# A change to a kernel

A Trainium2 kernel in raw Bass. Each change is traced through the code before it is run; then its result is given, and at the end why.

## The inputs

From the reference program:

~~~python
D_MODEL = 1024
BATCH = 1
SEQ = 512
DEPTH = 2
N_MEM = 256
N_MIXERS = 2
N_GLA = (DEPTH + 1) // 2
N_CONV = DEPTH // 2
GLA_HEADS = 4
GLA_DK = 128
GLA_DV = 256
GLA_QK = GLA_HEADS * GLA_DK
GLA_V = GLA_HEADS * GLA_DV
GLA_GATE_RANK = 16
GLA_GATE_NORM = 16.0
GLA_CHUNK = 64
CONV_CH = D_MODEL
CONV_WIDTH = 31
MEM_HEADS = 4
MEM_DH = 128
MEM_W = MEM_HEADS * MEM_DH
D_FF = 2816
ALPHA = (2 * DEPTH) ** 0.25
BETA = (8 * DEPTH) ** -0.25
LN_EPS = 1e-5
RMS_EPS = 1e-6
GLA_IN = 2 * GLA_QK + 2 * GLA_V + GLA_GATE_RANK + MEM_W
GLA_OUT_IN = GLA_V + MEM_W
CONV_IN = 2 * CONV_CH + MEM_W
CONV_OUT_IN = CONV_CH + MEM_W
kernel_name = "hybrid_gla_conformer_deepnorm_memory"
_drawn_inputs = setup_inputs
def setup_inputs(seed: int = 0) -> dict:
    key = jax.random.key(seed)
    ks = jax.random.split(key, 20)
    nrm = lambda k, shape, s: jax.random.normal(k, shape, jnp.float32) * s
    return {
        "x": nrm(ks[0], (BATCH, SEQ, D_MODEL), 1.0),
        "mem": nrm(ks[1], (BATCH, N_MEM, D_MODEL), 1.0),
        "ln_g": 1.0 + nrm(ks[2], (DEPTH, 3, D_MODEL), 0.01),
        "ln_b": nrm(ks[3], (DEPTH, 3, D_MODEL), 0.01),
        "ffn1_w_gu": nrm(ks[4], (DEPTH, D_MODEL, 2 * D_FF), D_MODEL ** -0.5),
        "ffn1_w_down": nrm(ks[5], (DEPTH, D_FF, D_MODEL), BETA * D_FF ** -0.5),
        "ffn2_w_gu": nrm(ks[6], (DEPTH, D_MODEL, 2 * D_FF), D_MODEL ** -0.5),
        "ffn2_w_down": nrm(ks[7], (DEPTH, D_FF, D_MODEL), BETA * D_FF ** -0.5),
        "mem_w_kv": nrm(ks[8], (DEPTH, D_MODEL, 2 * MEM_W), D_MODEL ** -0.5),
        "gla_w_in": nrm(ks[9], (N_GLA, D_MODEL, GLA_IN), D_MODEL ** -0.5),
        "gla_w_gate2": nrm(ks[10], (N_GLA, GLA_GATE_RANK, GLA_QK), GLA_GATE_RANK ** -0.5),
        "gla_b_gate": nrm(ks[11], (N_GLA, GLA_QK), 0.01),
        "gla_g_onorm": 1.0 + nrm(ks[12], (N_GLA, GLA_DV), 0.01),
        "gla_w_out": nrm(ks[13], (N_GLA, GLA_OUT_IN, D_MODEL), BETA * GLA_OUT_IN ** -0.5),
        "conv_w_in": nrm(ks[14], (N_CONV, D_MODEL, CONV_IN), D_MODEL ** -0.5),
        "conv_w_dw": nrm(ks[15], (N_CONV, CONV_WIDTH, CONV_CH), CONV_WIDTH ** -0.5),
        "conv_b_dw": nrm(ks[16], (N_CONV, CONV_CH), 0.01),
        "conv_ln_g": 1.0 + nrm(ks[17], (N_CONV, CONV_CH), 0.01),
        "conv_ln_b": nrm(ks[18], (N_CONV, CONV_CH), 0.01),
        "conv_w_out": nrm(ks[19], (N_CONV, CONV_OUT_IN, D_MODEL), BETA * CONV_OUT_IN ** -0.5),
    }
def setup_inputs(seed=0):
    import zlib
    import numpy as np
    out = dict(_drawn_inputs(seed))
    spreads = {}
    factors = {'gla_w_gate2': 3.108,
     'gla_b_gate': 24.252,
     'gla_g_onorm': 55.629,
     'conv_b_dw': 8.0,
     'conv_ln_g': 53.668,
     'conv_ln_b': 54.165,
     'mem': 3.328,
     'mem_w_kv': 3.24}
    for name, (base, spread) in spreads.items():
        noise = np.random.default_rng([zlib.crc32(name.encode()), seed]).standard_normal(out[name].shape)
        drawn = base * np.exp(spread * noise) if base else spread * noise
        out[name] = __import__('jax').numpy.asarray(drawn.astype(out[name].dtype))
    for name, factor in factors.items():
        out[name] = (out[name] * factor).astype(out[name].dtype)
    return out
~~~

## The kernel

This version passes the check below. Parts that the changes do not touch are left out, as marked.

~~~python
from contextlib import ExitStack
import concourse.bass as bass
from concourse import mybir
ALU = mybir.AluOpType
ACT = mybir.ActivationFunctionType
F32 = mybir.dt.float32
F32R = mybir.dt.float32r
I32 = mybir.dt.int32
AX_X = mybir.AxisListType.X
P = 128
SEQ = 512
D = 1024
DK = D // P
# ... lines 14 to 16 left out
FF = 2816
FK = FF // P
# ... lines 19 to 29 left out
GATE_NORM = 16.0
# ... lines 31 to 34 left out
ROW_BDW = 2 * ROW_B
ROW_CG, ROW_CB = ROW_BDW + DK, ROW_BDW + 2 * DK
ROW_GATE = ROW_BDW + 3 * DK
ROW_ONORM = ROW_GATE + HEADS
ROWS = ROW_ONORM + 2
# ... lines 40 to 43 left out
CONV_N, CONV_OUT_N = 146, 160
DIAG_N = CONV_N + 10
N_CHUNKS = 206
DOWN_K = [6, 6, 6, 4]
A_K, B_K = 4, 8
# ... lines 49 to 51 left out
LN_GLA_OUT, LN_CONV, LN_CONV_OUT = 1, 4, 5
# ... lines 53 to 56 left out
def build(nc, a, out):
    kv_dram = nc.dram_tensor("kv_scratch", (DEPTH, P, 2048), F32, kind="Internal").ap()
    with ExitStack() as ctx:
# ... lines 60 to 69 left out
        xhi = sb("xhi", [P, DK, SEQ], F32R)
        xlo = sb("xlo", [P, DK, SEQ], F32R)
        u = sb("u", [P, DK, SEQ])
        raw = sb("raw", [P, 2, 8, 256])
        whi = sb("whi", [P, 2, 8, 256], F32R)
        wlo = sb("wlo", [P, 2, 8, 256], F32R)
# ... lines 76 to 81 left out
        diag_mean, diag_rstd = delta, rstd
        tiny = sb("tiny", [P, 72])
        mean_sq, sq_mean, var, rs = tiny[:, 0:8], tiny[:, 8:12], tiny[:, 12:16], tiny[:, 16:20]
        rms_v, rms_r, minus_half = tiny[:, 20:36], tiny[:, 36:52], tiny[:, 52:68]
        prm = sb("prm", [P, ROWS])
        w_dw = sb("w_dw", [P, DK * WIDTH])
        ident = sb("ident", [P, P])
# ... lines 89 to 102 left out
        _, states, att0 = views(
            ("q_k", [P, 8, SEQ], F32), ("states", [P, 2, 7, 256], F32), ("att0", [P, TB, P], F32))
        _, r_act, _, y_lo, y_hi = views(
# ... lines 106 to 124 left out
        bank = [ctx.enter_context(nc.psum_tensor(f"bank{i}", [P, SEQ], F32)) for i in range(8)]
# ... lines 126 to 128 left out
        hi_ready, lo_ready, w_used = sem("hi_ready"), sem("lo_ready"), sem("w_used")
# ... lines 130 to 137 left out
        shift_mm, shift_ready, stats_mm, stat_step, var_ready, rs_ready, mean_diag, rstd_diag, bcast_mm = (
            sem(n) for n in ("shift_mm", "shift_ready", "stats_mm", "stat_step", "var_ready",
                             "rs_ready", "mean_diag", "rstd_diag", "bcast_mm"))
        centred, normed, affine_done, x_hi_ready, x_ready = (
            sem(n) for n in ("centred", "normed", "affine_done", "x_hi_ready", "x_ready"))
# ... lines 143 to 155 left out
        conv_evac, glu_done, taps_done, conv_pad, tap_split, cin_hi_done, cin_done = (
            sem(n) for n in ("conv_evac", "glu_done", "taps_done", "conv_pad", "tap_split",
                             "cin_hi_done", "cin_done"))
# ... lines 159 to 161 left out
        def _(sp):
            def load(n, s, src, free=None):
                if not isinstance(n, int) or n >= 2:
                    sp.wait_ge(lo_ready, n - 1 if free is None else free)
# ... lines 166 to 219 left out
            sp.wait_ge(x_ready, 8 * (LN_FFN[0] + 2))
            sp.wait_ge(kv_stored, 64)
            sp.dma_start(kv_of[0], kv_dram[0]).then_inc(kv_loaded, 16)
            with sp.Fori(0, 6) as i:
# ... lines 224 to 230 left out
            with sp.Fori(0, 2) as i:
# ... lines 232 to 235 left out
            sp.wait_ge(x_ready, 8 * (LN_FFN[2] + 2))
# ... lines 237 to 241 left out
            out_proj(a["conv_w_out"][0], CONV_OUT_N, free=DIAG_N)
# ... lines 243 to 250 left out
        def _(pool):
            def split_lo(n, s, kc=8, width=256, after_dve=False):
                pool.wait_ge(hi_ready, n + 1)
                if after_dve:
                    pool.wait_ge(lo_ready, n)
                nc.gpsimd.tensor_tensor(wlo[:, s, 0:kc, 0:width], raw[:, s, 0:kc, 0:width],
                                        whi[:, s, 0:kc, 0:width].bitcast(F32), ALU.subtract).then_inc(lo_ready, 1)
            def lo_of_x(ln, lo, hi):
                if ln >= 0:
# ... lines 260 to 265 stand in the diff
                pool.wait_ge(var_ready, ln + 1)
                nc.gpsimd.tensor_tensor(rs, var, minus_half[:, 0:TB], ALU.pow).then_inc(rs_ready, 1)
            def ffn(f):
                n0 = FFN_N[f]
                split_lo(n0 + 2, 0, after_dve=True)
                split_lo(n0 + 3, 1)
                with pool.Fori(1, FK // 2 - 1) as i:
                    split_lo(n0 + 2 * i + 2, 0)
                    split_lo(n0 + 2 * i + 3, 1)
                down(n0 + FK)
            def down(n0):
                split_lo(n0, 0, 6)
                split_lo(n0 + 1, 1, 6)
                with pool.Fori(0, 3) as p:
# ... lines 280 to 284 left out
            nc.gpsimd.memset(ident[:, :], 0.0).then_inc(consts, 1)
            pool.wait_ge(consts, 2)
            nc.gpsimd.affine_select(out=ident[:, :], in_=ident[:, :], compare_op=ALU.not_equal, fill=1.0,
# ... lines 288 to 293 left out
            lo_of_x(-1, xlo, xhi)
# ... lines 295 to 299 left out
            lo_of_x(LN_FFN[0], xlo, xhi)
# ... lines 301 to 309 left out
            with pool.Fori(0, 5) as i:
# ... lines 311 to 316 left out
            with pool.Fori(0, 2) as q:
                for c in range(4):
                    split_lo(GLA_OUT_N + 4 * q + c, c % 2, (A_K, A_K, B_K, B_K)[c])
            split_lo(FFN_N[1], 0)
            lo_of_x(LN_GLA_OUT, xlo, xhi)
            ffn(1)
            split_lo(FFN_N[2], 0)
            lo_of_x(LN_FFN[1], xlo, xhi)
# ... lines 325 to 328 left out
            def glu(i, c_evac):
                pool.wait_ge(conv_evac, c_evac)
                for t in range(2):
                    nc.gpsimd.tensor_tensor(conv_in[:, 2 * i + t, PAD:PAD + SEQ], conv_in[:, 2 * i + t, PAD:PAD + SEQ],
                                            act_out[t], ALU.mult).then_inc(glu_done, 1)
# ... lines 334 to 349 left out
            def diag_lo(g):
                kc = TAPS_K[g]
                pool.wait_ge(hi_ready, DIAG_N + g + 1)
                taps = w_tap_lo[:, :].bitcast(F32).rearrange("p (t j) -> p j t", t=2)[:, 8 * g:8 * g + kc, :]
                for t in range(2):
                    last = nc.gpsimd.tensor_tensor(
# ... lines 356 to 374 left out
        def _(act):
            def split_hi(turn, s, kc=8, width=256, late=False):
# ... lines 377 to 379 left out
                if not isinstance(n, int) or n >= 2:
                    act.wait_ge(w_used, n - 1)
                loads = turn + 1 if not isinstance(turn, int) or n < DIAG_N else turn - 1
# ... lines 383 to 385 left out
                nc.scalar.copy(whi[:, s, 0:kc, 0:width], raw[:, s, 0:kc, 0:width]).then_inc(hi_ready, 1)
            def ffn_pair(f, i, nxt):
                t0 = FFN_N[f] // 2
                act.wait_ge(w_used, FFN_N[f] + 2 * i + 1)
                split_hi(t0 + i + 1, 0, 8 if nxt else DOWN_K[0], late=f == 3)
                for t in range(2):
                    if not isinstance(i, int) or f + i > 0:
                        act.wait_ge(h_done, FK * f + 2 * i)
                    nc.scalar.activation(act_out[t], bank[t][:, :], ACT.Silu).then_inc(silu_done, 1)
                act.wait_ge(w_used, FFN_N[f] + 2 * i + 2)
# ... lines 396 to 398 left out
                for t in range(2):
                    act.wait_ge(mul_done, FK * f + 2 * i + t + 1)
                    nc.scalar.copy(h_hi[:, bass.ds(2 * i + t, 1), :], act_out[t].rearrange("p (a s) -> p a s", a=1)).then_inc(h_hi_done, 1)
# ... lines 402 to 411 left out
            def shift_copy(ln):
                act.wait_ge(shift_mm, ln + 1)
                nc.scalar.activation(shift, bank[4][:, :], ACT.Copy, scale=1.0 / P).then_inc(shift_ready, 1)
            def down_pair(f, p, last=False):
                t0 = (FFN_N[f] + FK) // 2 + 2 * p
                for c in range(3):
                    kc = 8 if last and c >= 2 else DOWN_K[(c + 2) % 4]
                    width = P if last and c == 2 and f in (0,) else 256
                    split_hi(t0 + 1 + c // 2, c % 2, kc, width, late=f == 3)
                if isinstance(p, int) and p == 0:
                    shift_copy(LN_FFN[f])
                squares(LN_FFN[f], p)
                split_hi(t0 + 2, 1, 8 if last else DOWN_K[1], P if last and f == 0 else 256, late=f == 3)
            def out_proj(ln, n0):
                for q in range(2):
                    t0 = n0 // 2 + 2 * q
                    if ln == LN_GLA_OUT or q:
                        split_hi(t0 + 1, 0, B_K)
                        split_hi(t0 + 1, 1, B_K)
                    if q == 0:
                        shift_copy(ln)
                    squares(ln, 2 * q)
                    split_hi(t0 + 2, 0, A_K if q == 0 else 8)
                    squares(ln, 2 * q + 1)
# ... lines 436 to 452 stand in the diff
                ffn_pair(f, 0, True)
                with act.Fori(1, FK // 2 - 1) as i:
                    ffn_pair(f, i, True)
                ffn_pair(f, FK // 2 - 1, False)
                down_pair(f, 0)
                with act.Fori(1, 3) as p:
                    down_pair(f, p)
                down_pair(f, 3, last=True)
                if f < 3:
                    norm(LN_FFN[f])
            def exps_of(m, h):
# ... lines 464 to 468 left out
                for b in range(TB):
                    nc.scalar.activation(probs[:, b, :], bank[4 + b // 2][:, (b % 2) * 256:(b % 2) * 256 + 256],
                                         ACT.Exp, scale=MEM_SCALE, bias=neg_max[:, b:b + 1],
                                         accum_out=row_sum[:, b:b + 1]).then_inc(p_exp, 1)
            def probs_back(m, h):
# ... lines 474 to 478 left out
                nc.scalar.copy(probs_t[:, 0, :], bank[6][:, :]).then_inc(pt_evac, 1)
            def mo_hi_copy(m, h):
                g = HEADS * m + h
                act.wait_ge(mo_mm, g + 1)
                nc.scalar.copy(mo_hi_of[m][:, h, :], bank[7][:, :]).then_inc(mo_hi_done, 1)
            split_hi(0, 0)
            split_hi(0, 1)
            for k in range(DK):
                act.wait_ge(tr_done, 1 + k)
                nc.scalar.copy(kv_t[:, 0, k, :], bank[4 + k % 4][:, 0:NMEM]).then_inc(mem_hi_ready, 1)
                act.wait_ge(mem_hi_ready, 2 * k + 1)
                nc.scalar.copy(mem_hi[:, k, :], kv_t[:, 0, k, :]).then_inc(mem_hi_ready, 1)
            for k in range(DK):
                act.wait_ge(tr_done, 1 + DK + k)
                nc.scalar.copy(u[:, k, :], bank[4 + k % 4][:, :]).then_inc(tr_evac, 1)
                act.wait_ge(tr_evac, 1 + k)
                nc.scalar.copy(xhi[:, k, :], u[:, k, :]).then_inc(x_hi_ready, 1)
            act.wait_ge(tr_done, 2 * DK + 1)
            nc.scalar.copy(prm[:, :], bank[4][:, 0:ROWS]).then_inc(tr_evac, 1)
            act.wait_ge(tr_done, 2 * DK + 2)
            nc.scalar.copy(w_dw[:, :], bank[5][:, 0:DK * WIDTH]).then_inc(tr_evac, 1)
            act.wait_ge(tr_evac, DK + 2)
            nc.scalar.copy(w_tap_hi[:, :], w_dw[:, PE_C * WIDTH:DK * WIDTH]).then_inc(tap_split, 1)
            for n in range(8):
                act.wait_ge(w_used, n + 1)
                split_hi(n // 2 + 1, n % 2)
                for t in range(2):
                    if n == 0 and t == 0:
                        act.wait_ge(mem_ready, DK)
                    nc.scalar.copy(kv_t[:, n // 4, 2 * (n % 4) + t, :], bank[2 * (n % 2) + t][:, 0:NMEM]).then_inc(kv_evac, 1)
            for j in range(4):
                act.wait_ge(kvv_done, j + 1)
                nc.scalar.copy(kv_v[:, j // 2, j % 2, :], bank[4 + j][:, :]).then_inc(kvv_evac, 1)
# ... lines 512 to 520 left out
            def step(j, kc=8, width=256):
                act.wait_ge(w_used, GLA_N + j + 1)
                split_hi(t0 + (j + 2) // 2, j % 2, kc, width)
            def gate(h):
                act.wait_ge(z_mm, h + 1)
                act.wait_ge(gate_chain, 3 * h + 1)
                nc.scalar.activation(exp_a, bank[Z_BANK[h]][:, :], ACT.Abs,
                                     bias=prm[:, ROW_GATE + h:ROW_GATE + h + 1]).then_inc(gate_act, 1)
                act.wait_ge(gate_act, 3 * h + 1)
                nc.scalar.activation(exp_a, exp_a, ACT.Exp, scale=-1.0).then_inc(gate_act, 1)
                act.wait_ge(gate_act, 3 * h + 2)
                nc.scalar.activation(exp_a, exp_a, ACT.Ln, bias=1.0).then_inc(gate_act, 1)
            def decays(h):
# ... lines 534 to 537 left out
                nc.scalar.activation(exp_a, b_h, ACT.Exp, scale=1.0 / GATE_NORM).then_inc(exps, 1)
                nc.scalar.activation(exp_b, b_h, ACT.Exp, scale=-1.0 / GATE_NORM).then_inc(exps, 1)
                nc.scalar.activation(exp_last[:, h, :], bk[:, h, CHUNK - 1:SEQ:CHUNK], ACT.Exp,
                                     scale=1.0 / GATE_NORM).then_inc(exps, 1)
                act.wait_ge(prods, 4 * h + 2)
                nc.scalar.activation(exp_a, gate_t, ACT.Exp, scale=1.0 / GATE_NORM).then_inc(exps, 1)
            def to_sbuf(dst, b):
                nc.scalar.copy(dst, bank[b][:, :]).then_inc(gla_evac, 1)
            step(0)
            nc.scalar.copy(a_t, bank[0][0:RANK, :]).then_inc(gla_evac, 1)
# ... lines 548 to 578 left out
            def kd_evac(h):
                act.wait_ge(kdt_mm, h + 1)
                nc.scalar.copy(bk[:, h, :], bank[4][:, :]).then_inc(kdt_evac, 1)
            kd_evac(0)
            for h in range(HEADS):
                if h + 1 < HEADS:
                    kd_evac(h + 1)
                for e, tmp in ((0, exp_a), (1, exp_b)):
                    b = bank[2 * (h % 2) + e][:, :]
                    act.wait_ge(o_mm, 2 * h + e + 1)
                    nc.scalar.copy(u[:, 2 * h + e, :], b).then_inc(o_read, 1)
# ... lines 590 to 592 left out
            for j in range(4):
# ... lines 594 to 596 left out
                for k in (range(0, 4) if j == 2 else range(4, 8) if j == 3 else ()):
                    act.wait_ge(y_ready, k + 1)
                    nc.scalar.copy(y_hi[:, k, :], u[:, k, :]).then_inc(y_hi_done, 1)
# ... lines 600 to 603 left out
            def conv_step(j, kc=8):
                act.wait_ge(w_used, CONV_N + j + 1)
                split_hi(t0 + (j + 2) // 2, j % 2, kc)
            def diag_hi(g):
                act.wait_ge(w_used, DIAG_N + g - 1)
                for j in range(TAPS_K[g]):
                    for t in range(2):
                        w = w_tap_hi[:, t * WIDTH + 8 * g + j:t * WIDTH + 8 * g + j + 1].bitcast(F32)
                        last = nc.scalar.activation(whi[:, g % 2, j, t * P:(t + 1) * P], ident[:, :], ACT.Copy, scale=w)
                last.then_inc(hi_ready, 1)
            def a_copies(i):
                for t in range(2):
                    nc.scalar.copy(conv_in[:, 2 * i + t, PAD:PAD + SEQ], bank[t][:, :]).then_inc(conv_evac, 1)
            def sigmoids(i):
                if i:
                    act.wait_ge(glu_done, 2 * i)
                for t in range(2):
                    nc.scalar.activation(act_out[t], bank[2 + t][:, :], ACT.Sigmoid).then_inc(conv_evac, 1)
            for i in range(2):
# ... lines 623 to 625 left out
                sigmoids(i)
            for c in range(2):
                conv_step(4 + c)
                for t in range(2):
                    nc.scalar.copy(qm_c[:, 2 * c + t, :], bank[2 * c + t][:, :]).then_inc(conv_evac, 1)
# ... lines 631 to 633 left out
            probs_back(1, 0)
            shift_copy(LN_CONV)
            conv_step(7)
            sigmoids(2)
            mo_hi_copy(1, 0)
            exps_of(1, 1)
            for t in range(2):
                act.wait_ge(glu_done, 4 + t + 1)
                nc.scalar.copy(cin_hi[:, t, :], conv_in[:, PE_C + t, :]).then_inc(cin_hi_done, 1)
# ... lines 643 to 650 stand in the diff
            diag_hi(2)
            probs_back(1, 2)
            squares(LN_CONV, 1)
            diag_hi(3)
# ... lines 655 to 657 left out
            probs_back(1, 3)
            split_hi(CONV_OUT_N // 2, 1, A_K)
            for t in range(2):
                c = PE_C + t
                nc.scalar.activation(u[:, c, :], bank[2 + t][:, :], ACT.Identity,
                                     bias=prm[:, ROW_BDW + c:ROW_BDW + c + 1]).then_inc(conv_evac, 1)
            mo_hi_copy(1, 3)
            squares(LN_CONV, 2)
            squares(LN_CONV, 3)
            split_hi(CONV_OUT_N // 2 + 1, 0, B_K)
            split_hi(CONV_OUT_N // 2 + 1, 1, B_K)
            affine(LN_CONV, c_hi, ROW_CG, ROW_CB, ACT.Silu)
# ... lines 670 to 672 left out
            for k in range(DK + 1):
                if k < DK:
                    g, b = ROW_G + LN_ROW[ln] * DK + k, ROW_B + LN_ROW[ln] * DK + k
                    act.wait_ge(normed, 8 * ln + k + 1)
                    nc.scalar.activation(u[:, k, :], u[:, k, :], ACT.Identity, scale=prm[:, g:g + 1],
                                         bias=prm[:, b:b + 1]).then_inc(affine_done, 1)
                if k:
# ... lines 680 to 683 left out
                    nc.scalar.copy(out_tok[:, j % 4, :, :],
                                   bank[j % 4][:, :].rearrange("p (b e) -> p b e", b=TB)).then_inc(fin_evac, 1)
        @block.vector
        def _(dve):
            def split_lo(n, s, kc=8, width=256):
# ... lines 689 to 691 left out
                nc.vector.tensor_tensor(wlo[:, s, 0:kc, 0:width], raw[:, s, 0:kc, 0:width],
                                        whi[:, s, 0:kc, 0:width].bitcast(F32), ALU.subtract).then_inc(lo_ready, 1)
            def ffn_pair(f, i):
                for t in range(2):
                    dve.wait_ge(w_used, FFN_N[f] + 2 * i + 2)
                    dve.wait_ge(silu_done, FK * f + 2 * i + t + 1)
                    nc.vector.tensor_tensor(act_out[t], act_out[t], bank[2 + t][:, :], ALU.mult).then_inc(mul_done, 1)
                for t in range(2):
                    dve.wait_ge(h_hi_done, FK * f + 2 * i + t + 1)
# ... lines 701 to 724 left out
            def residual_pair(ln, p, n_used, coef, b0=0, last=False):
                for t in range(2):
                    d = 2 * p + t
                    first = isinstance(d, int) and d == 0
# ... lines 729 to 731 left out
                    src = u if RES_PER[ln] == 1 else xlo[:, :, :].bitcast(F32)
                    if first:
                        nc.vector.tensor_scalar(u[:, 0, :], src[:, 0, :], ALPHA, None, ALU.mult).then_inc(res_done, 1)
                    else:
                        nc.vector.scalar_tensor_tensor(out=blk(u, d), in0=blk(src, d), scalar=ALPHA, in1=shift,
                                                       op0=ALU.mult, op1=ALU.subtract).then_inc(res_done, 1)
                    dve.wait_ge(res_done, res + 1)
                    if RES_PER[ln] == 2:
                        nc.vector.scalar_tensor_tensor(out=blk(u, d), in0=blk(xhi[:, :, :].bitcast(F32), d), scalar=ALPHA,
                                                       in1=blk(u, d), op0=ALU.mult, op1=ALU.add).then_inc(res_done, 1)
# ... lines 742 to 744 left out
                    else:
                        dve.wait_ge(w_used, n_used)
                    nc.vector.scalar_tensor_tensor(out=blk(u, d), in0=bank[b0 + t][:, :], scalar=coef, in1=blk(u, d),
                                                   op0=ALU.mult, op1=ALU.add).then_inc(y_evac, 1)
                    if first:
                        take_shift(ln)
                    elif not (last and t == 1):
# ... lines 752 to 754 left out
            def residual_ffn(ln, n0):
                residual_pair(ln, 0, n0 + 4, 0.5)
                with dve.Fori(1, 3) as p:
                    residual_pair(ln, p, n0 + 4 * p + 4, 0.5)
                residual_pair(ln, 3, n0 + 16, 0.5, last=True)
# ... lines 760 to 779 stand in the diff
                    nc.vector.tensor_tensor(u[:, k, :], u[:, k, :], bank[6][:, :], ALU.subtract).then_inc(centred, 1)
                def scale(k):
                    dve.wait_ge(centred, 8 * ln + k + 1)
                    nc.vector.tensor_tensor(u[:, k, :], u[:, k, :], bank[7][:, :], ALU.mult).then_inc(normed, 1)
                dve.wait_ge(bcast_mm, 2 * ln + 1)
# ... lines 785 to 787 left out
                for k in range(DK):
                    scale(k)
                    if k + 2 < DK:
                        centre(k + 2)
            def ffn(f):
                ffn_pair(f, 0)
                with dve.Fori(1, FK // 2) as i:
                    ffn_pair(f, i)
                residual_ffn(LN_FFN[f], FFN_N[f] + FK)
                norm(LN_FFN[f])
            def maxima(m, h):
# ... lines 799 to 805 left out
                nc.vector.tensor_scalar(neg_max, row_max, -MEM_SCALE, None, ALU.mult).then_inc(neg_max_done, 1)
            def normalise(m, h):
# ... lines 808 to 812 left out
                for b in range(TB):
                    nc.vector.tensor_scalar(probs[:, b, :], probs[:, b, :], inv_sum[:, b:b + 1], None,
                                            ALU.mult).then_inc(p_norm, 1)
            def probs_back(m, h):
# ... lines 817 to 822 left out
            def mo_lo_part(m, h):
                dve.wait_ge(mo_hi_done, HEADS * m + h + 1)
                nc.vector.tensor_tensor(mo_lo_of[m][:, h, :], bank[7][:, :], mo_hi_of[m][:, h, :].bitcast(F32),
                                        ALU.subtract).then_inc(mo_done, 1)
# ... lines 827 to 830 left out
            dve.wait_ge(x_ready, 8 * (LN_FFN[0] + 2))
            nc.vector.memset(reset, 1.0).then_inc(reset_done, 1)
            dve.wait_ge(reset_done, 1)
            nc.vector.memset(reset[:, 0:SEQ:CHUNK], 0.0).then_inc(gate_chain, 1)
            def gate(h):
                dve.wait_ge(gate_act, 3 * h + 3)
                nc.vector.tensor_scalar(gate_t, bank[Z_BANK[h]][:, :], prm[:, ROW_GATE + h:ROW_GATE + h + 1], 0.0,
# ... lines 838 to 841 left out
                nc.vector.tensor_tensor_scan(bk[:, h, :], reset, gate_t, 0.0, ALU.mult, ALU.add).then_inc(gate_chain, 1)
            def decayed(h):
# ... lines 844 to 853 left out
                nc.vector.scalar_tensor_tensor(out=qkv[:, h, :], in0=qkv[:, h, :], scalar=GLA_SCALE, in1=exp_a,
                                               op0=ALU.mult, op1=ALU.mult).then_inc(prods, 1)
                dve.wait_ge(exps, 4 * h + 2)
                nc.vector.tensor_tensor(ke[:, h, :], qkv[:, 4 + h, :], exp_b, ALU.mult).then_inc(prods, 1)
                dve.wait_ge(exps, 4 * h + 4)
                nc.vector.tensor_tensor(qkv[:, 4 + h, :], qkv[:, 4 + h, :], exp_a, ALU.mult).then_inc(prods, 1)
# ... lines 860 to 895 left out
            for h in range(HEADS):
                s_h = states[:, h % 2, :, :]
                for c in range(7):
# ... lines 899 to 904 left out
                    else:
                        dve.wait_ge(state_done, 7 * h + c)
                        nc.vector.scalar_tensor_tensor(out=s_h[:, c, :], in0=s_h[:, c - 1, :],
                                                       scalar=exp_last[:, h, c:c + 1], in1=add,
                                                       op0=ALU.mult, op1=ALU.add).then_inc(state_done, 1)
# ... lines 910 to 914 left out
            nc.vector.tensor_scalar(rms_v, bank[4][:, 0:16], 1.0 / 256, RMS_EPS, ALU.mult, ALU.add).then_inc(rms_var, 1)
# ... lines 916 to 918 left out
            for h in range(HEADS):
                dve.wait_ge(rms_bcast, h + 1)
                for k in (2 * h, 2 * h + 1):
                    g = ROW_ONORM + k % 2
                    nc.vector.scalar_tensor_tensor(out=u[:, k, :], in0=u[:, k, :], scalar=prm[:, g:g + 1],
                                                   in1=bank[4 + h][:, :], op0=ALU.mult, op1=ALU.mult).then_inc(y_scaled, 1)
                for k in (2 * h, 2 * h + 1):
                    dve.wait_ge(y_scaled, k + 1)
                    dve.wait_ge(gla_evac, 21 + k + 1)
                    nc.vector.tensor_tensor(u[:, k, :], u[:, k, :], r_act[:, k, :], ALU.mult).then_inc(y_ready, 1)
# ... lines 929 to 939 left out
            def taps(i, between):
                dve.wait_ge(glu_done, 2 * i + 2 if i < 2 else DK)
                for j in range(WIDTH):
                    for t in range(2):
                        c = 2 * i + t
                        src = conv_in[:, c, j:j + SEQ]
                        w = w_dw[:, c * WIDTH + j:c * WIDTH + j + 1]
                        if j == 0:
                            nc.vector.tensor_scalar(u[:, c, :], src, w, prm[:, ROW_BDW + c:ROW_BDW + c + 1],
                                                    ALU.mult, ALU.add).then_inc(taps_done, 1)
                        else:
                            dve.wait_ge(taps_done, 2 * WIDTH * i + 2 * (j - 1) + t + 1)
                            nc.vector.scalar_tensor_tensor(out=u[:, c, :], in0=src, scalar=w, in1=u[:, c, :],
                                                           op0=ALU.mult, op1=ALU.add).then_inc(taps_done, 1)
                    for step, *which in between.get(j, ()):
                        step(*which)
            def take_out_shift(i):
                for t in range(2):
                    d = 2 * i + t
                    if d == 0:
                        take_shift(LN_CONV)
                        continue
                    nc.vector.tensor_tensor(u[:, d, :], u[:, d, :], shift, ALU.subtract).then_inc(y_evac, 1)
                    if d < DK - 1:
                        add_sum(LN_CONV, d)
            def add_squares(i):
                if i:
                    add_square(LN_CONV, 2 * i, 0)
                if i < 3:
                    add_square(LN_CONV, 2 * i + 1, 1)
            dve.wait_ge(x_ready, 8 * (LN_FFN[2] + 2))
            dve.wait_ge(conv_pad, 1)
            taps(0, {27: [(maxima, 1, 0)], 30: [(normalise, 1, 0)]})
            dve.wait_ge(taps_done, 2 * WIDTH)
            dve.sem_inc(y_evac, 1)
            taps(1, {3: [(probs_back, 1, 0)], 14: [(mo_lo_part, 1, 0), (maxima, 1, 1)], 17: [(normalise, 1, 1)],
                     23: [(probs_back, 1, 1)]})
            dve.wait_ge(taps_done, 4 * WIDTH)
            mo_lo_part(1, 1)
            maxima(1, 2)
            take_out_shift(0)
# ... lines 981 to 990 stand in the diff
            add_squares(3)
            norm(LN_CONV)
            dve.wait_ge(x_ready, 8 * (LN_CONV + 2))
            residual_out(LN_CONV_OUT, CONV_OUT_N)
# ... lines 995 to 998 left out
        def _(pe):
            def mm3(to, s, k, t, hi, lo, start, stop):
                w = slice(t * P, t * P + P)
                nc.tensor.matmul(to, whi[:, s, k, w], hi, start=start, stop=False)
                nc.tensor.matmul(to, whi[:, s, k, w], lo, start=False, stop=False)
# ... lines 1004 to 1015 stand in the diff
                    pe.wait_ge(silu_done, FK * f + 2 * i)
                chunk(n, 0, (0, 1), 8 * (LN_FFN[f] if f else 0) if isinstance(i, int) else None)
                if not isinstance(i, int):
                    pe.wait_ge(mul_done, FK * f + 2 * i)
                chunk(n + 1, 1, (2, 3))
            def down_pair(f, p):
                ln, n = LN_FFN[f], FFN_N[f] + FK + 4 * p
                first = isinstance(p, int)
# ... lines 1024 to 1037 stand in the diff
                        elif c == len(DOWN_K) - 1:
                            last.then_inc(y_even, 1)
                    k0 += kc
            def shift_sum(ln):
                pe.wait_ge(y_evac, 8 * ln + 1)
                nc.tensor.matmul(bank[4][:, :], ones[:, :], u[:, 0, :], start=True, stop=True).then_inc(shift_mm, 1)
            def column_sums(c0, x, start, stop):
                for b in range(TB):
# ... lines 1046 to 1060 stand in the diff
                nc.tensor.matmul(bank[7][:, :], ones[:, :], diag_rstd, start=True, stop=True).then_inc(bcast_mm, 1)
            def ffn(f):
                ffn_pair(f, 0)
                with pe.Fori(1, FK // 2) as i:
# ... lines 1065 to 1072 stand in the diff
                pe.wait_ge(lo_ready, n + 1)
                pe.wait_ge(mo_done, HEADS * (m + 1))
                if p >= 2:
                    pe.wait_ge(y_evac, 8 * ln + 2 * (p - 2) + 2)
                for t in range(2):
                    for k in range(A_K):
                        last = mm3(bank[b0 + t][:, :], p % 2, k, t, mo_hi[:, k, :], mo_lo[:, k, :], k == 0, False)
                last.then_inc(w_used, 1)
            def out_b(ln, n0, p, y_h, y_l, done, base):
                n, b0 = n0 + 4 * (p // 2) + 2 + p % 2, 2 * (p % 2)
                pe.wait_ge(lo_ready, n + 1)
                for t in range(2):
# ... lines 1085 to 1090 stand in the diff
                g = HEADS * m + h
                kt = kv_of[m][:, 0:1024].rearrange("p (h m) -> p h m", h=HEADS)
                pe.wait_ge(kv_loaded, 16 * (m + 1))
                if g:
                    pe.wait_ge(p_exp, 4 * g)
# ... lines 1096 to 1100 left out
            def transposes(m, h):
# ... lines 1102 to 1107 left out
                for j in range(MB):
                    for b in range(TB):
                        last = nc.tensor.transpose(bank[6 + j][:, b * P:(b + 1) * P],
                                                   probs[:, b, j * P:(j + 1) * P], ident[:, :])
# ... lines 1112 to 1123 left out
            for k in range(DK):
                if k >= 4:
                    pe.wait_ge(mem_hi_ready, 2 * (k - 4) + 1)
                for b in range(MB):
                    last = nc.tensor.transpose(bank[4 + k % 4][:, b * P:(b + 1) * P], mem_in[:, b, k * P:(k + 1) * P], ident[:, :])
                last.then_inc(tr_done, 1)
            pe.wait_ge(x_loaded, 16)
            for k in range(DK):
# ... lines 1132 to 1135 left out
                for b in range(TB):
                    last = nc.tensor.transpose(bank[4 + k % 4][:, b * P:(b + 1) * P], xin[:, b, k * P:(k + 1) * P], ident[:, :])
# ... lines 1138 to 1140 left out
            nc.tensor.transpose(bank[4][:, 0:ROWS], rows_in[:, :], ident[0:ROWS, 0:ROWS]).then_inc(tr_done, 1)
            pe.wait_ge(tr_evac, 6)
            for k in range(DK):
                last = nc.tensor.transpose(bank[5][:, k * WIDTH:(k + 1) * WIDTH], dw_in[:, k * P:(k + 1) * P],
                                           ident[0:WIDTH, 0:WIDTH])
            last.then_inc(tr_done, 1)
            for n in range(8):
# ... lines 1148 to 1155 left out
                last.then_inc(w_used, 1)
# ... lines 1157 to 1240 left out
            for h in range(HEADS):
# ... lines 1242 to 1247 left out
                for e in range(2):
                    to = bank[2 * (h % 2) + e]
# ... lines 1250 to 1288 left out
            stats(LN_GLA_OUT)
# ... lines 1290 to 1292 left out
            def diag_chunk(g):
                pe.wait_ge(lo_ready, DIAG_N + g + 1)
# ... lines 1295 to 1297 left out
                for j in range(TAPS_K[g]):
                    tap = 8 * g + j
                    for t in range(2):
                        last = mm3(bank[2 + t][:, :], g % 2, j, t, cin_hi[:, t, tap:tap + SEQ], cin_lo[:, t, tap:tap + SEQ],
                                   tap == 0, tap == WIDTH - 1)
                last.then_inc(w_used, 1)
            def conv_chunk(j, read=None):
                if read is not None:
# ... lines 1306 to 1315 left out
            shift_sum(LN_CONV)
# ... lines 1317 to 1319 left out
            pe.wait_ge(shift_ready, LN_CONV + 1)
# ... lines 1321 to 1330 left out
            scores(1, 3)
            diag_chunk(2)
            transposes(1, 3)
            diag_chunk(3)
            outputs(1, 3)
# ... lines 1336 to 1341 stand in the diff
                    for p in (2, 3):
                        out_a(LN_CONV_OUT, CONV_OUT_N, p, 1, mo_hi_c, mo_lo_c)
                for p in (2 * q, 2 * q + 1):
                    out_b(LN_CONV_OUT, CONV_OUT_N, p, c_hi, c_lo, x_ready, 8 * (LN_CONV + 1))
                    if p == 0:
                        shift_sum(LN_CONV_OUT)
            stats(LN_CONV_OUT)
            ffn(3)
            for k in range(DK):
                pe.wait_ge(affine_done, 8 * LN_FFN[3] + k + 1)
                if k >= 4:
                    pe.wait_ge(fin_evac, k - 3)
                for b in range(TB):
                    last = nc.tensor.transpose(bank[k % 4][:, b * P:(b + 1) * P], u[:, k, b * P:(b + 1) * P], ident[:, :])
# ... lines 1356 to 1359 left out
def kernel(**inputs):
# ... lines 1361 to 1370 left out
    out = nc.dram_tensor("out_0_dram", (1, SEQ, D), _mybir.dt.float32, kind="ExternalOutput").ap()
# ... lines 1372 to 1374 left out
~~~

## The check

Each version is built for the chip and then run in the instruction-level simulator with its race detector on. The run must end, and the outputs must be finite and agree with the reference within bounds. A version can fail by a data race, a semaphore race, a deadlock, NaN or inf, wrong values, a read of memory that it has not written, or a refusal by the build. The simulator fills memory that was never written with NaN and refuses most reads of bytes that still belong to an earlier tile.

## Change 1, to the kernel above

~~~diff
--- before.py
+++ after.py
@@ -260,6 +260,8 @@
                     rsqrt(ln)
                 for k in range(DK):
                     pool.wait_ge(x_hi_ready, 8 * (ln + 1) + k + 1)
+                    if ln >= 0:
+                        pool.wait_ge(affine_done, 8 * ln + k + 1)
                     nc.gpsimd.tensor_tensor(lo[:, k, :], u[:, k, :], hi[:, k, 0:SEQ].bitcast(F32),
                                             ALU.subtract).then_inc(x_ready, 1)
             def rsqrt(ln):
@@ -436,17 +438,23 @@
                     split_hi(t0 + 2, 1, A_K if q == 0 else 8)
                 norm(ln)
             def affine(ln, hi, g_row, b_row, func=ACT.Identity):
-                def one(k):
+                def of(k, to):
+                    return nc.scalar.activation(to[:, k, 0:SEQ], u[:, k, :], func, scale=prm[:, g_row + k:g_row + k + 1],
+                                                bias=prm[:, b_row + k:b_row + k + 1])
+                def rounded(k):
+                    act.wait_ge(affine_done, 8 * ln + k + 1)
+                    nc.scalar.copy(hi[:, k, 0:SEQ], u[:, k, :]).then_inc(x_hi_ready, 1)
+                for k in range(2):
                     act.wait_ge(normed, 8 * ln + k + 1)
-                    nc.scalar.activation(u[:, k, :], u[:, k, :], func, scale=prm[:, g_row + k:g_row + k + 1],
-                                         bias=prm[:, b_row + k:b_row + k + 1]).then_inc(affine_done, 1)
-                one(0)
-                for k in range(DK):
-                    if k + 1 < DK:
-                        one(k + 1)
-                    if hi is not None:
-                        act.wait_ge(affine_done, 8 * ln + k + 1)
-                        nc.scalar.copy(hi[:, k, 0:SEQ], u[:, k, :]).then_inc(x_hi_ready, 1)
+                    of(k, hi).then_inc(x_hi_ready, 1)
+                    act.wait_ge(x_hi_ready, 8 * (ln + 1) + k + 1)
+                    of(k, u).then_inc(affine_done, 1)
+                for k in range(2, DK):
+                    act.wait_ge(normed, 8 * ln + k + 1)
+                    of(k, u).then_inc(affine_done, 1)
+                    if k > 2:
+                        rounded(k - 1)
+                rounded(DK - 1)
             def norm(ln, hi=xhi):
                 affine(ln, hi, ROW_G + LN_ROW[ln] * DK, ROW_B + LN_ROW[ln] * DK)
             def ffn(f):
@@ -643,8 +651,8 @@
             diag_hi(0)
             a_copies(2)
             probs_back(1, 1)
+            sigmoids(3)
             diag_hi(1)
-            sigmoids(3)
             mo_hi_copy(1, 1)
             exps_of(1, 2)
             squares(LN_CONV, 0)
@@ -760,20 +768,25 @@
             def residual_out(ln, n0):
                 for p in range(4):
                     residual_pair(ln, p, n0 + 4 * (p // 2) + 3 + p % 2, 1.0, b0=2 * (p % 2), last=p == 3)
+            def diagonal(to, values, b):
+                return nc.vector.tensor_scalar(to[:, b * P:(b + 1) * P], ident[:, :], values[:, b:b + 1], None, ALU.mult)
             def diagonals(to, values, done):
                 for b in range(TB):
-                    last = nc.vector.tensor_scalar(to[:, b * P:(b + 1) * P], ident[:, :], values[:, b:b + 1], None, ALU.mult)
+                    last = diagonal(to, values, b)
                 last.then_inc(done, 1)
             def norm(ln):
                 dve.wait_ge(stats_mm, ln + 1)
                 nc.vector.tensor_scalar(mean_sq, bank[5][:, 0:8], 1.0 / D, None, ALU.mult).then_inc(stat_step, 1)
                 dve.wait_ge(stat_step, 3 * ln + 1)
                 nc.vector.tensor_tensor(sq_mean, mean_sq[:, 0:TB], mean_sq[:, 0:TB], ALU.mult).then_inc(stat_step, 1)
+                diagonal(diag_mean, mean_sq, 0)
                 dve.wait_ge(stat_step, 3 * ln + 2)
                 nc.vector.tensor_tensor(var, mean_sq[:, TB:2 * TB], sq_mean, ALU.subtract).then_inc(stat_step, 1)
+                diagonal(diag_mean, mean_sq, 1)
                 dve.wait_ge(stat_step, 3 * ln + 3)
                 nc.vector.tensor_scalar(var, var, 0.0, LN_EPS, ALU.max, ALU.add).then_inc(var_ready, 1)
-                diagonals(diag_mean, mean_sq, mean_diag)
+                diagonal(diag_mean, mean_sq, 2)
+                diagonal(diag_mean, mean_sq, 3).then_inc(mean_diag, 1)
                 dve.wait_ge(rs_ready, ln + 1)
                 diagonals(diag_rstd, rs, rstd_diag)
                 def centre(k):
@@ -981,10 +994,9 @@
             take_out_shift(1)
             normalise(1, 2)
             taps(2, {4: [(probs_back, 1, 2), (add_squares, 0)], 10: [(add_squares, 1), (mo_lo_part, 1, 2), (maxima, 1, 3)],
-                     13: [(normalise, 1, 3)], 20: [(probs_back, 1, 3)]})
+                     13: [(normalise, 1, 3)], 20: [(probs_back, 1, 3)], 26: [(mo_lo_part, 1, 3)]})
             dve.wait_ge(taps_done, 6 * WIDTH)
             take_out_shift(2)
-            mo_lo_part(1, 3)
             dve.wait_ge(conv_evac, 22)
             take_out_shift(3)
             add_squares(2)
@@ -1004,12 +1016,27 @@
                 return nc.tensor.matmul(to, wlo[:, s, k, w], hi, start=False, stop=stop)
             def chunk(n, s, banks, ready=None):
                 pe.wait_ge(lo_ready, n + 1)
-                for k in range(DK):
-                    if ready is not None:
-                        pe.wait_ge(x_ready, ready + k + 1)
-                    for t, b in enumerate(banks):
-                        last = mm3(bank[b][:, :], s, k, t, xhi[:, k, :], xlo[:, k, :], k == 0, k == DK - 1)
+                if ready is not None:
+                    last = by_halves(s, banks, xhi, xlo, ready, True)
+                else:
+                    for k in range(DK):
+                        for t, b in enumerate(banks):
+                            last = mm3(bank[b][:, :], s, k, t, xhi[:, k, :], xlo[:, k, :], k == 0, k == DK - 1)
                 last.then_inc(w_used, 1)
+            def by_halves(s, banks, hi, lo, ready, start):
+                for k in range(DK + 1):
+                    if k < DK:
+                        pe.wait_ge(x_hi_ready, ready + k + 1)
+                        for t, b in enumerate(banks):
+                            for half in (whi, wlo):
+                                nc.tensor.matmul(bank[b][:, :], half[:, s, k, t * P:t * P + P], hi[:, k, 0:SEQ],
+                                                 start=(start and k == 0 and half is whi), stop=False)
+                    if k:
+                        pe.wait_ge(x_ready, ready + k)
+                        for t, b in enumerate(banks):
+                            last = nc.tensor.matmul(bank[b][:, :], whi[:, s, k - 1, t * P:t * P + P], lo[:, k - 1, :],
+                                                    start=False, stop=(k == DK))
+                return last
             def ffn_pair(f, i):
                 n = FFN_N[f] + 2 * i
                 if not isinstance(i, int):
@@ -1024,14 +1051,16 @@
                 k0 = 0
                 for c, kc in enumerate(DOWN_K):
                     pe.wait_ge(lo_ready, n + c + 1)
-                    if first:
+                    if first and p == 0:
                         pe.wait_ge(h_done, FK * f + k0 + kc)
                         if c == 0:
                             pe.wait_ge(silu_done, FK * (f + 1))
                     for t in range(2):
-                        if c == 0 and not first:
+                        if c == 0 and not (first and p == 0):
                             pe.wait_ge(y_evac, 8 * ln + 2 * p - 1 + t)
                         for k in range(k0, k0 + kc):
+                            if first and p == 3 and t == 1 and k == FK - 1:
+                                sums_u(ln)
                             last = mm3(bank[t][:, :], c % 2, k - k0, t, h_hi[:, k, :], h_lo[:, k, :], k == 0, k == FK - 1)
                         if t == 1:
                             last.then_inc(w_used, 1)
@@ -1046,15 +1075,18 @@
                     last = nc.tensor.matmul(bank[5][:, c0 + b:c0 + b + 1], x[:, b * P:(b + 1) * P], ones[:, 0:1],
                                             start=(start and b == 0), stop=(stop and b == TB - 1), skip_group_check=True)
                 return last
-            def stats(ln):
+            def sums_u(ln):
                 pe.wait_ge(u_acc, 6 * ln + 6)
                 column_sums(0, usum, True, False)
+            def stats(ln):
                 pe.wait_ge(q_acc, 6 * ln + 6)
                 column_sums(TB, qsum, False, False)
                 pe.wait_ge(y_evac, 8 * ln + 8)
                 column_sums(0, u[:, DK - 1, :], False, False)
                 pe.wait_ge(sq_done, 8 * ln + 8)
                 column_sums(TB, sq[1], False, True).then_inc(stats_mm, 1)
+                for _ in range(6):
+                    nc.tensor.matmul(bank[4][:, :], xhi[:, 0, 0:P], xhi[:, 0, :], start=True, stop=True)
                 pe.wait_ge(mean_diag, ln + 1)
                 nc.tensor.matmul(bank[6][:, :], ones[:, :], diag_mean, start=True, stop=True).then_inc(bcast_mm, 1)
                 pe.wait_ge(rstd_diag, ln + 1)
@@ -1065,8 +1097,9 @@
                     ffn_pair(f, i)
                 down_pair(f, 0)
                 shift_sum(LN_FFN[f])
-                with pe.Fori(1, 4) as p:
+                with pe.Fori(1, 3) as p:
                     down_pair(f, p)
+                down_pair(f, 3)
                 stats(LN_FFN[f])
             def out_a(ln, n0, p, m, mo_hi, mo_lo):
                 n, b0 = n0 + 4 * (p // 2) + p % 2, 2 * (p % 2)
@@ -1085,6 +1118,8 @@
                     for k in range(B_K):
                         if p == 0 and t == 0:
                             pe.wait_ge(done, base + k + 1)
+                        if p == 3 and t == 1 and k == B_K - 1:
+                            sums_u(ln)
                         last = mm3(bank[b0 + t][:, :], p % 2, k, t, y_h[:, k, :], y_l[:, k, :], False, k == B_K - 1)
                     last.then_inc(w_used if t else y_even, 1)
             def scores(m, h):
@@ -1336,6 +1371,7 @@
             out_a(LN_CONV_OUT, CONV_OUT_N, 0, 1, mo_hi_c, mo_lo_c)
             pe.wait_ge(conv_evac, 22)
             out_a(LN_CONV_OUT, CONV_OUT_N, 1, 1, mo_hi_c, mo_lo_c)
+            sums_u(LN_CONV)
             stats(LN_CONV)
             for q in range(2):
                 if q:
~~~

### Trace

1. Hunks in order.
 - Pool `lo_of_x`: adds a wait on `affine_done` for ln >= 0.
 - ACT `affine`: blocks 0 and 1 go to `hi` directly, then to `u`; blocks 2 to 7 as before. Semaphores `x_hi_ready`, `affine_done`.
 - ACT conv section: `sigmoids(3)` moves in front of `diag_hi(1)`. Banks 2 and 3, `act_out`, `conv_evac`.
 - DVE `norm`: the four `diag_mean` products are interleaved with the statistics.
 - DVE conv: `mo_lo_part(1, 3)` moves to tap 26 of `taps(2)`.
 - PE `chunk`: `by_halves`, hi products before lo products. Banks given by the caller.
 - PE `down_pair`, `out_b`, `stats`: `sums_u` split off (bank 5), six filler matmuls into bank 4, p = 3 peeled out of the loop, a call of `sums_u(LN_CONV)`.

2. `affine`, ln = 0. Block 0: `of(0, hi)` raises `x_hi_ready` to 9, ACT waits for 8*1+0+1 = 9, then `of(0, u)` overwrites `u` and raises `affine_done` to 1. Block 1 gives 10 and 2. At k = 2 `affine_done` becomes 3; at k = 3 it becomes 4 and `rounded(2)` waits for 3, then raises `x_hi_ready` to 11. The final `rounded(7)` gives 16. Both counts rise in block order, eight per norm. Could Pool subtract from an unscaled `u`? For blocks 0 and 1 `x_hi_ready` now comes before the write of `u`, but the added `affine_done` wait of 8*ln+k+1 covers it. With ln = -1 the wait is skipped, and there `u` is written before `xhi`. Closed.

3. `by_halves` with f = 1: ready = 8*LN_FFN[1] = 16. Both semaphores carry 8 per norm after the first 8, so 17 to 24 belong to LN_GLA_OUT. For k = 0, whi with start=True, then wlo, for each bank; k = 1 to 7 add hi products and the lo product of k-1; k = 8 does only lo block 7 with stop=True. That is the same three products per k. `wlo` is covered by `lo_ready` at the top of `chunk`. The hi read is covered by `x_hi_ready`, the lo read by `x_ready`. Closed.

4. `sums_u` inside `down_pair(f, 3)`. Could PE wait for a sum that needs PE's next matmul? At c = 3, t = 0 runs k = 18 to 21 and posts `y_even`; t = 1 reaches k = 21 and waits for `u_acc` 6*ln+6. That sixth sum concerns d = 6, the t = 0 half. The printed `else` branch shows `w_used` as one of the two waits and PE posts `y_even` for the even half; the branch condition itself is left out. On ACT the third split of that pair needs only `w_used` n0+15, posted by c = 2, so ACT is not held by c = 3. `out_b` at p = 3, t = 1 is alike: t = 0 has posted `y_even`. With p = 3 an integer, `not (first and p == 0)` gives the waits `y_evac` 8*ln+5 and +6, as the loop gave. No cycle appears.

5. Bank 5 opens earlier, while bank 1 or 3 is accumulating. The start flag clears bits of its own bank only, as the Trainium skill's PSUM page states, so the open group is untouched. The order usum, qsum, last block is kept, and LN_CONV has its own call.

6. The six fillers write bank 4 and read `xhi[:, 0, :]`. The bank's last reader is `shift_copy`, or score readers in the conv block; the fillers follow waits on `y_evac` 8*ln+8 and `sq_done`, and DVE needed the shift to reach those. ACT rewrites `xhi` only after `normed`, which follows `bcast_mm`, issued after the fillers; the Trainium skill's TensorE page has matmuls completing in program order. Closed.

7. DVE `norm`: `diagonal(diag_mean, mean_sq, 0)` comes after the wait for `stat_step` 3*ln+1, so `mean_sq` is complete. `mean_diag` is posted by the fourth product. Closed. `mo_lo_part(1, 3)` at tap 26 needs `mo_hi_copy(1, 3)`; ACT reaches it with `maxima` at tap 10, `probs_back` at 20 and `add_squares` 0 and 1 already issued on DVE. `squares(LN_CONV, 2)` comes later on ACT, so no cycle.

8. `sigmoids(3)` on ACT. It reads `bank[2 + t]`, with one wait of its own: `act.wait_ge(glu_done, 6)`, which frees `act_out` and says nothing of banks 2 and 3. Which PE chunk fills them? CONV_N = 146 and DIAG_N = 156 leave ten conv chunks; the tenth, j = 9, ends at `w_used` = 156. The first eight carry pairs 0 and 1, the queries, and the pair used for `cin_hi` (`sigmoids(2)` after `conv_step(7)`, which waits for `w_used` 154). The two left are j = 8 for `a_copies(2)` in banks 0 and 1, and j = 9 for `sigmoids(3)`.

9. Waits before each. `diag_hi(0)` waits for `w_used` DIAG_N-1 = 155, so j = 8 is done and `a_copies(2)` is safe. `diag_hi(1)` waits for `w_used` DIAG_N = 156, j = 9. In the old order that wait stood in front of `sigmoids(3)`; now it stands behind it. What remains is 155, which excludes j = 9.

10. Could `probs_back(1, 1)` stand in for it? It follows `transposes(1, 1)` on PE, whose place against chunk 9 is in left-out lines. The visible rhythm is `scores(1, 3)`, `diag_chunk(2)`, `transposes(1, 3)`, `diag_chunk(3)`, `outputs(1, 3)`: the second chunk follows the transposes. ACT mirrors it with `diag_hi(0)`, `probs_back(1, 1)`, `diag_hi(1)`. By that rhythm chunk 9 follows `transposes(1, 1)`, so the wait there does not reach it. ACT would read banks 2 and 3 while PE writes them.

11. Weighing: steps 2 to 7 close. Step 9 removes the only printed wait between chunk 9's matmuls and the ACT read of banks 2 and 3; only an unprinted PE order could restore it. The same missing edge could give wrong gates, but the unordered bank access would be reported first. The forecast is a data race on PSUM banks 2 and 3.

Verdict before the run: it fails with a data race (chance of passing: 25 in 100).

### Result

The version failed with a data race.

~~~text
PsumBankConflict: PSUM bank conflict (core 0): Activation READ(bank2) and the earlier PE WRITE(bank2) both use PSUM bank 2, partitions 0-31, and nothing orders them: the earlier instruction is PE instruction #7033 and engine Activation is only synchronized with PE instructions through #7008.
Prior Instruction I-9167 :  PE Matmult out=[dt.float32@bank2_set:[[512, 128], [1, 512]]] in=[dt.float32r@xhi_set+1536:[[4096, 128], [1, 512]], dt.float32r@wlo_set+2816:[[4096, 128], [1, 128]]] start_tensor_calc=False stop_tensor_calc=False tile_size=(128, 128) tile_position=(0, 0) 
Current Instruction I-2266 : ACT Activation wait:S[glu_done]>=6 out=[dt.float32@scratch_set+3584:[[4608, 128], [1, 512]]] in=[dt.float32@bank2_set:[[512, 128], [1, 512]], 0, 1, 0] func=ActivationFunctionType.Sigmoid  update:S[conv_evac]++1
~~~

## Trying a fix

Step 9 found this fault. The ACT `Sigmoid` waiting for `glu_done` 6 reads bank 2 behind PE #7008 only; PE #7033 still writes it. Its `wlo_set+2816` is slot 1, block 3, t = 0, fitting chunk j = 9. A wait for `w_used` DIAG_N = 156 before `sigmoids(3)` restores the edge without moving it back.

~~~diff
--- before.py
+++ after.py
@@ -652,4 +652,5 @@
             a_copies(2)
             probs_back(1, 1)
+            act.wait_ge(w_used, DIAG_N)
             sigmoids(3)
             diag_hi(1)
~~~

Chunk j = 9 raises `w_used` to 156 on its last matmul, so both banks are complete before ACT reads them. `diag_hi(1)` already waits for 156, and the chunk's own hi split was issued by `conv_step(7)`, so the earlier wait should close no cycle. No count changes. The remaining risk is a fault the first one hid, in the early `sums_u`, the fillers or `mo_lo_part(1, 3)`; the trace closes these, so a pass is likely. Chance of passing: 85 in 100.

The patched version passed the check.

The pass bears out the cause: with the count of 156 awaited before `sigmoids(3)`, no conflict remains, and the rest of the change ran through the check with it, though no run tested those hunks alone; the patched version was not run on a chip. The patch cures the fault with no order beyond what the read needs. `sigmoids(3)` still precedes the work of `diag_hi(1)`.

## Why change 1 failed

A read of a finished sum in PSUM must be ordered, by a wait or a chain of waits, after the last matmul of that sum, and no unordered matmul may write the same bank and quadrant meanwhile. The rule comes from the code and the message. Before the change the wait that opens `diag_hi(1)` gave that cover by its place alone.

A chip is exposed too (not run): the sigmoid could take a partial sum, and the Trainium skill's PSUM page says overlapping accesses to one bank and quadrant raise `PSUM_COLLISION`.

The trace in hindsight. Steps 8 and 9 decided the case, and both hold: ten conv chunks, a `glu_done` wait that covers only `act_out`, and a count of 155 where the read needs 156.

Step 10 rested on left-out PE lines and inferred the place of chunk 9 from the printed rhythm of scores and diagonal chunks. The message settles that doubt, since it finds no order between the read and a matmul of that chunk. Step 8's assignment of the chunks to pairs also leaned on unprinted lines, and the message's slot and bank agree with it.

The trace named no second independent fault, and the patched version showed none.

To carry over. When a PSUM read is moved ahead of a block that begins with a semaphore wait, recount which producer the waits still in front of it cover; a wait on another resource, such as `glu_done` for `act_out`, guards the bank only if what it counts is itself ordered after that producer.
